# Two-layer trunk of causal attention, state-space mixing and gated feed-forward

A Trainium2 kernel in Tile, and a series of changes to it. Each change is traced through the code, then its result is given.

The kernel keeps the hidden state in eight SBUF tiles `h` and runs two layers of input projection, attention, state-space branch, output projections and a gated feed-forward block. Weights are loaded by DMA into `raw` and split into `hi` and `lo` parts, and `product` sums three matmuls per 128-row block in each half of a PSUM tile. Generators weave the state-space preparation and the state-space branch into the projections, the attention and the feed-forward block. Tagged pools hand out slots for operand pairs, temporaries, weights and PSUM accumulators, and a "prep" or "side" pool is opened and closed around the state-space work. No semaphore is written by hand: the framework records every tile access and places the waits between engines, DMAs and reused slots.

## The inputs

The reference program's inputs, by name, type and shape:

~~~text
x: float32 [1, 512, 1024]
meta_tokens: float32 [16, 1024]
norm_mix_g: float32 [2, 1024]
w_in: float32 [2, 1024, 1216]
q_norm_g: float32 [2, 384]
w_uq: float32 [2, 384, 768]
kv_norm_g: float32 [2, 256]
w_ukv: float32 [2, 256, 1024]
ssm_a_re: float32 [2, 32, 64]
ssm_a_im: float32 [2, 32, 64]
ssm_log_dt: float32 [2, 32]
ssm_b_re: float32 [2, 32, 64, 16]
ssm_b_im: float32 [2, 32, 64, 16]
ssm_c_re: float32 [2, 32, 16, 64]
ssm_c_im: float32 [2, 32, 16, 64]
ssm_d: float32 [2, 512]
w_glu: float32 [2, 512, 512]
attn_out_g: float32 [2, 512]
ssm_out_g: float32 [2, 512]
w_o: float32 [2, 1024, 1024]
norm_ffn_g: float32 [2, 1024]
w_gate: float32 [2, 1024, 2816]
w_up: float32 [2, 1024, 2816]
w_down: float32 [2, 2816, 1024]
final_norm_g: float32 [1024]
~~~

## The kernel

This version passes the check below.

~~~python
import math
from contextlib import ExitStack
import numpy as np
import concourse.bass as bass
import concourse.tile as tile
from concourse import mybir
from concourse._compat import with_exitstack
F32 = mybir.dt.float32
F32R = mybir.dt.float32r
BF16 = mybir.dt.bfloat16
I32 = mybir.dt.int32
AF = mybir.ActivationFunctionType
ALU = mybir.AluOpType
AX = mybir.AxisListType
D = 1024
SEQ = 512
DEPTH = 2
NM = 16
L = SEQ + NM
HALF = L // 2
NH = 4
G = 32
HC = 16
CT = 8
PAIRS = 15
SINGLES = 5
NC = L // CT
FFN = 2816
NHT = FFN // 128
EPS = 1e-6
SCALE = 1.0 / math.sqrt(192.0)
FFN_PHASES = (7, 7, 8)
WEAVE = ((3, 2, 2), (1, 1, 1))
MAGIC = 12582912.0
GLU_FIRST = (0, 1)
WIN = ([0, 1, 2, 3, 4, 5, 6, 7, 8, 9], [4, 5, 0, 7, 8, 9, 6, 1, 2, 3])
LATER = (0, 0)
ON = dict(sq="V", pn="V", klo="V", qlo="V", tab=("V", "P"), X="V", C="P", ptlo="V", vlo="V", rv="V", fv="V", rot="V", rot2="V", sub="V",
          gelu="V", smlo="V", split="V", wmix="P", small="V", ropem="V")
WC = 1024
SW = 528
TW = 72
MW = 1024 + 8 * TW
GAIN = {}
_c = 0
for _n, _k in (("mix", 8), ("q", 3), ("kv", 2), ("attn", 4), ("ssm", 4), ("ffn", 8), ("d", 4)):
    GAIN[_n] = (_c, _k)
    _c += _k
GAINS_L = _c
GAINS = GAINS_L * DEPTH + 8
@with_exitstack
def trunk(ctx: ExitStack, tc: tile.TileContext, A, out, dbg=None):
    nc = tc.nc
    dbg = dbg or {}
    def pool(name, bufs=1, **kw):
        return ctx.enter_context(tc.tile_pool(name=name, bufs=bufs, **kw))
    cp, wp, pp = pool("cp"), pool("wp", 2), pool("pp", PAIRS)
    sp, np_ = pool("sp", SINGLES), pool("np", 8)
    ps, ps1 = pool("ps", 2, space=bass.MemoryType.PSUM), pool("ps1", 1, space=bass.MemoryType.PSUM)
    dp = pool("dp", space=bass.MemoryType.DRAM)
    V, S, P, T = nc.vector, nc.scalar, nc.gpsimd, nc.tensor
    E_ = {"V": V, "P": P, "S": S}
    def on(k, i=None):
        v = ON[k]
        return E_[v[i % len(v)] if i is not None else v]
    def pair(name):
        return pp.tile([128, 2, L], F32R, tag="pair", name=name)
    def single(name):
        return sp.tile([128, L], F32, tag="single", name=name)
    scope = {}
    def enter(n):
        leave()
        scope["cm"] = tc.tile_pool(name=f"{n}{len(mats)}", bufs=1)
        scope["p"] = scope["cm"].__enter__()
    def leave():
        if "cm" in scope:
            scope.pop("cm").__exit__(None, None, None)
    def side(tag, w, bufs, name=None, dt=F32):
        return scope["p"].tile([128, w], dt, tag=tag, name=name or tag, bufs=bufs)
    def wide(name):
        return sp.tile([128, 1360], F32, tag="wide", name=name, bufs=2)
    third, turn = {}, [0]
    def psum(attention):
        if third:
            third["cm"].__exit__(None, None, None)
        third["cm"] = tc.tile_pool(name=f"th{turn[0]}", bufs=2 if attention else 1, space=bass.MemoryType.PSUM)
        third["p"], third["att"] = third["cm"].__enter__(), attention
    def acc2(name="acc"):
        turn[0] += 1
        p = third["p"] if turn[0] % 3 == 0 and not third["att"] else ps
        return p.tile([128, 2, 512], F32, tag="acc", name=name)
    def acc1(name):
        return third["p"].tile([128, 512], F32, tag="att", name=name)
    def halves(ap):
        return ap.rearrange("p (a b) -> p a b", a=2)
    def pv(p, w=HALF):
        return p[:, :, 0:w]
    def dump(name, ap):
        if name in dbg:
            nc.sync.dma_start(dbg[name], ap)
    def tt(e, o, a, b, op):
        e.tensor_tensor(out=o, in0=a, in1=b, op=op)
    def mul(e, o, a, b):
        tt(e, o, a, b, ALU.mult)
    psum(False)
    h = []
    for k in range(8):
        t = cp.tile([128, L], F32, name=f"h{k}")
        nc.sync.dma_start(t, A["hT"][:, k, :])
        h.append(t)
    cst = cp.tile([128, 514], F32, name="cst")
    nc.scalar.dma_start(cst, A["cst"])
    gains = cp.tile([128, GAINS], F32, name="gains")
    nc.scalar.dma_start(gains, A["gains"])
    ident, ones = cst[:, 0:128], cst[:, 128:256]
    swap, sneg, spos = cst[:, 384:512], cst[:, 512:513], cst[:, 513:514]
    rope = cp.tile([128, 2 * L], F32, name="rope")
    nc.scalar.dma_start(rope, A["rope"])
    rcos, rsin = rope[:, 0:L], rope[:, L:2 * L]
    identb = cp.tile([128, 128], BF16, name="identb")
    maskb = cp.tile([128, 128], BF16, name="maskb")
    S.copy(identb, ident)
    S.copy(maskb, cst[:, 256:384])
    def gain(l, n, k):
        c, _ = GAIN[n]
        c += l * GAINS_L + k
        return gains[:, c:c + 1]
    def wload(src, lo_on=V):
        n = src.shape[-1]
        raw = wp.tile([128, WC], F32, tag="raw", name="raw", bufs=3)
        nc.sync.dma_start(raw[:, :n], src)
        hi = wp.tile([128, WC], F32R, tag="whi", name="whi")
        lo = wp.tile([128, WC], F32R, tag="wlo", name="wlo")
        S.copy(hi[:, :n], raw[:, :n])
        tt(lo_on, lo[:, :n], raw[:, :n], hi[:, :n].bitcast(F32), ALU.subtract)
        return hi, lo
    def product(acc, w, off, xs, cols=(0, L)):
        c0, hw = cols[0], (cols[1] - cols[0]) // 2
        hi, lo = w
        n = len(xs)
        for k, x in enumerate(xs):
            c = slice(off + k * 128, off + (k + 1) * 128)
            for j, (wt, xi) in enumerate(((hi, 0), (hi, 1), (lo, 0))):
                for a in range(2):
                    T.matmul(acc[:, a, 0:hw], wt[:, c], x[:, xi, c0 + a * hw:c0 + (a + 1) * hw],
                             start=k == 0 and j == 0, stop=k == n - 1 and j == 2)
    def linear(xs, src, evac, lo_on=V, ms=None, cols=lambda m: (0, L)):
        K = len(xs)
        per = src.shape[-1] // (K * 128)
        late = None
        for c in range(src.shape[0]) if ms is None else ms:
            w = wload(src[c], lo_on)
            for i in range(per):
                acc = acc2()
                product(acc, w, i * K * 128, xs, cols(c * per + i))
                if late is not None:
                    evac(*late)
                late = c * per + i, acc
                yield
        evac(*late)
        yield
    def run(g):
        for _ in g:
            pass
    def split(dst, src, scale=None, E=None):
        hi, lo = dst
        if scale is None:
            S.copy(hi, src)
            tt(E or V, lo, src, hi.bitcast(F32), ALU.subtract)
        else:
            S.activation(hi, src, AF.Copy, scale=scale)
            (E or V).scalar_tensor_tensor(out=lo, in0=src, scalar=scale, in1=hi.bitcast(F32), op0=ALU.mult, op1=ALU.subtract)
    class Squares:
        def __init__(self, on=V, cols=(0, L)):
            self.acc, self.on, self.cols = None, on, cols
        def add(self, src, spare=False):
            c = slice(*self.cols)
            t = src if spare else single("sq")
            S.activation(t[:, c], src[:, c], AF.Square)
            if self.acc is None:
                self.acc = t
            else:
                tt(self.on, self.acc[:, c], self.acc[:, c], t[:, c], ALU.add)
    def rsqrt(y, t, m):
        V.tensor_single_scalar(out=t.bitcast(I32), in_=m.bitcast(I32), scalar=1, op=ALU.logical_shift_right)
        V.tensor_scalar(out=y.bitcast(I32), in0=t.bitcast(I32), scalar1=-1, scalar2=0x5F3759DF, op0=ALU.mult, op1=ALU.add)
        for _ in range(3):
            mul(V, t, y, y)
            V.scalar_tensor_tensor(out=t, in0=t, scalar=-0.5, in1=m, op0=ALU.mult, op1=ALU.mult)
            V.scalar_tensor_tensor(out=y, in0=t, scalar=1.5, in1=y, op0=ALU.add, op1=ALU.mult)
    def blocks(cols):
        c0, c1 = cols
        return [(c0, c0 + 16)] * ((c1 - c0) % 128 > 0) + [(c, c + 128) for c in range(c0 + (c1 - c0) % 128, c1, 128)]
    def rnorm(squares, n, eps=EPS):
        bl, sq, r = blocks(squares.cols), squares.acc, sp.tile([128, L], F32, tag="nr", name="nr", bufs=3)
        k = len(bl)
        w = np_.tile([128, 15], F32, tag="nw", name="nw", bufs=3)
        m, t, y = (w[:, i * 5:i * 5 + k] for i in range(3))
        acc = ps1.tile([128, 512], F32, tag="norm", name="nacc")
        for i, (a, b) in enumerate(bl):
            T.matmul(acc[:, i:i + 1], sq[:, a:a + 128], ones[:, 0:1], start=True, stop=True)
        V.tensor_scalar(out=m, in0=acc[:, 0:k], scalar1=1.0 / n, scalar2=eps, op0=ALU.mult, op1=ALU.add)
        rsqrt(y, t, m)
        for js in (range(0, k - 2), range(k - 2, k)):
            p = ps1.tile([128, 512], F32, tag="norm", name="nrb")
            c0, c1 = bl[js[0]][0], bl[js[-1]][1]
            for j in js:
                a, b = bl[j]
                d = np_.tile([128, 128], F32, tag="diag", name="diag", bufs=2)
                d = d[0:b - a, 0:b - a]
                e = y[0:b - a, j:j + 1]
                if j % 2:
                    V.tensor_scalar(out=d, in0=ident[0:b - a, 0:b - a], scalar1=e, scalar2=None, op0=ALU.mult)
                else:
                    S.activation(d, ident[0:b - a, 0:b - a], AF.Copy, scale=e)
                T.matmul(p[:, a - c0:b - c0], ones[0:b - a, :], d, start=True, stop=True)
            if js[0]:
                V.tensor_copy(r[:, c0:c1], p[:, 0:c1 - c0])
            else:
                S.copy(r[:, c0:c1], p[:, 0:c1 - c0])
        return r, y
    NL = G
    prm, mats = {}, {}
    def small(name):
        return side("small", NL, 24, name)
    def prep_small(l):
        E = on("small")
        raw = side("ssmp", 3 * NL, 1)
        nc.scalar.dma_start(raw, A["ssmp"][l])
        lr, li, ldt = small("lr"), raw[:, NL:2 * NL], raw[:, 2 * NL:3 * NL]
        E.tensor_scalar(out=lr, in0=raw[:, 0:NL], scalar1=-1e-4, scalar2=None, op0=ALU.min)
        def rnd(o, x, c):
            E.tensor_scalar(out=o, in0=x, scalar1=c, scalar2=MAGIC, op0=ALU.mult, op1=ALU.add)
            E.tensor_scalar(out=o, in0=o, scalar1=-MAGIC, scalar2=None, op0=ALU.add)
        def stt(o, a, s, b, op0, op1):
            E.scalar_tensor_tensor(out=o, in0=a, scalar=s, in1=b, op0=op0, op1=op1)
        def exp(o, x):
            n, r, s = small("n"), small("r"), small("s")
            xc = small("xc")
            E.tensor_scalar(out=xc, in0=x, scalar1=-87.0, scalar2=88.0, op0=ALU.max, op1=ALU.min)
            rnd(n, xc, 1.4426950408889634)
            stt(r, n, -0.693359375, xc, ALU.mult, ALU.add)
            stt(r, n, 2.12194440e-4, r, ALU.mult, ALU.add)
            E.tensor_scalar(out=s, in0=r, scalar1=1.0 / 5040, scalar2=None, op0=ALU.mult)
            for c in (1.0 / 720, 1.0 / 120, 1.0 / 24, 1.0 / 6, 0.5, 1.0):
                stt(s, s, c, r, ALU.add, ALU.mult)
            e = side("int", NL, 2, "e", I32)
            E.tensor_scalar(out=n, in0=n, scalar1=127.0, scalar2=None, op0=ALU.add)
            V.tensor_copy(e, n)
            V.tensor_single_scalar(out=e, in_=e, scalar=23, op=ALU.logical_shift_left)
            stt(o, s, 1.0, e.bitcast(F32), ALU.add, ALU.mult)
        dt, mag, x, th = small("dt"), small("mag"), small("x"), small("th")
        exp(dt, ldt)
        yield
        mul(E, x, lr, dt)
        exp(mag, x)
        yield
        mul(E, th, li, dt)
        k, r, z, s, c = (small(n) for n in ("k", "r", "z", "s", "c"))
        rnd(k, th, 2.0 / math.pi)
        stt(r, k, -1.5703125, th, ALU.mult, ALU.add)
        stt(r, k, -4.837512969970703125e-4, r, ALU.mult, ALU.add)
        stt(r, k, -7.54978995489188216e-8, r, ALU.mult, ALU.add)
        mul(E, z, r, r)
        E.tensor_scalar(out=s, in0=z, scalar1=-1.9515295891e-4, scalar2=None, op0=ALU.mult)
        for v in (8.3321608736e-3, -1.6666654611e-1):
            stt(s, s, v, z, ALU.add, ALU.mult)
        stt(s, s, 1.0, r, ALU.add, ALU.mult)
        E.tensor_scalar(out=c, in0=z, scalar1=2.443315711809948e-5, scalar2=None, op0=ALU.mult)
        for v in (-1.388731625493765e-3, 4.166664568298827e-2, -0.5):
            stt(c, c, v, z, ALU.add, ALU.mult)
        E.tensor_scalar(out=c, in0=c, scalar1=1.0, scalar2=None, op0=ALU.add)
        yield
        m, am, b = small("m"), small("am"), small("b")
        rnd(m, k, 0.25)
        stt(m, m, -4.0, k, ALU.mult, ALU.add)
        stt(am, m, -1.0, m, ALU.mult, ALU.max)
        E.tensor_scalar(out=b, in0=am, scalar1=-1.0, scalar2=2.0, op0=ALU.mult, op1=ALU.add)
        mul(E, b, b, m)
        E.tensor_scalar(out=am, in0=am, scalar1=-1.0, scalar2=1.0, op0=ALU.mult, op1=ALU.add)
        cs, sn, t = small("cs"), small("sn"), small("t")
        mul(E, cs, am, c)
        mul(E, t, b, s)
        tt(E, cs, cs, t, ALU.subtract)
        mul(E, sn, am, s)
        mul(E, t, b, c)
        tt(E, sn, sn, t, ALU.add)
        yield
        pw = side("pw", 18 * NL, 1)
        pr, pi = (x.rearrange("p (t g) -> p t g", t=9) for x in (pw[:, 0:9 * NL], pw[:, 9 * NL:18 * NL]))
        E.memset(pr[:, 0], 1.0)
        E.memset(pi[:, 0], 0.0)
        mul(E, pr[:, 1], mag, cs)
        mul(E, pi[:, 1], mag, sn)
        tq = side("tq", 4 * NL, 1)
        tq = tq.rearrange("p (t g) -> p t g", t=4)
        def cmul(re, im, d, n, a0, br, bi):
            br, bi = (x.unsqueeze(1).to_broadcast([128, n, NL]) for x in (br, bi))
            t1 = tq[:, 0:n]
            dr, di, ar, ai = re[:, d:d + n], im[:, d:d + n], re[:, a0:a0 + n], im[:, a0:a0 + n]
            mul(E, dr, ar, br)
            mul(E, t1, ai, bi)
            tt(E, dr, dr, t1, ALU.subtract)
            mul(E, di, ar, bi)
            mul(E, t1, ai, br)
            tt(E, di, di, t1, ALU.add)
        cmul(pr, pi, 2, 1, 1, pr[:, 1], pi[:, 1])
        cmul(pr, pi, 3, 2, 1, pr[:, 2], pi[:, 2])
        cmul(pr, pi, 5, 4, 1, pr[:, 4], pi[:, 4])
        yield
        nr, den, u = small("nr"), small("den"), small("u")
        CR, CI = small("CR"), small("CI")
        ni = pi[:, 1]
        E.tensor_scalar(out=nr, in0=pr[:, 1], scalar1=-1.0, scalar2=None, op0=ALU.add)
        mul(E, den, lr, lr)
        mul(E, u, li, li)
        tt(E, den, den, u, ALU.add)
        V.reciprocal(out=den, in_=den)
        mul(E, CR, nr, lr)
        mul(E, u, ni, li)
        tt(E, CR, CR, u, ALU.add)
        mul(E, CR, CR, den)
        mul(E, CI, ni, lr)
        mul(E, u, nr, li)
        tt(E, CI, CI, u, ALU.subtract)
        mul(E, CI, CI, den)
        cc = side("cc", 3 * NL, 1)
        CRk, CIn, CIp = (cc[:, i * NL:(i + 1) * NL] for i in range(3))
        V.tensor_copy(CRk, CR)
        E.tensor_scalar(out=CIn, in0=CI, scalar1=sneg, scalar2=None, op0=ALU.mult)
        E.tensor_scalar(out=CIp, in0=CI, scalar1=spos, scalar2=None, op0=ALU.mult)
        pf = side("pf", 16 * NL, 1)
        prr, pir = (x.rearrange("p (t g) -> p t g", t=8) for x in (pf[:, 0:8 * NL], pf[:, 8 * NL:16 * NL]))
        for j in range(8):
            S.copy(prr[:, j], pr[:, 7 - j])
            S.activation(pir[:, j], pi[:, 7 - j], AF.Copy, scale=sneg)
        S.activation(pr, pr, AF.Copy, scale=spos)
        S.activation(pi, pi, AF.Copy, scale=-1.0)
        yield
        mag8 = cp.tile([128, NL], F32, tag="mag8", name="mag8", bufs=DEPTH)
        mul(E, mag8, mag, mag)
        mul(E, mag8, mag8, mag8)
        mul(E, mag8, mag8, mag8)
        def square(dr, di, ar, ai):
            q = small("q")
            mul(E, q, ai, ai)
            mul(E, dr, ar, ar)
            tt(E, dr, dr, q, ALU.subtract)
            stt(di, ar, 2.0, ai, ALU.mult, ALU.mult)
        def power2(a, n):
            for i in range(n):
                b2 = small("e0"), small("e1")
                square(*b2, *a)
                a = b2
            return a
        lo_ = side("el", 16 * NL, 1)
        hi_ = side("eh", 18 * NL, 1)
        lo = [x.rearrange("p (t g) -> p t g", t=8) for x in (lo_[:, 0:8 * NL], lo_[:, 8 * NL:16 * NL])]
        hi = [x.rearrange("p (t g) -> p t g", t=9) for x in (hi_[:, 0:9 * NL], hi_[:, 9 * NL:18 * NL])]
        a = power2((cs, sn), 3)
        E.tensor_scalar(out=a[1], in0=a[1], scalar1=sneg, scalar2=None, op0=ALU.mult)
        for x, n in ((lo, 3), (hi, 4)):
            E.memset(x[0][:, 0], 1.0)
            E.memset(x[1][:, 0], 0.0)
            for i in range(n):
                w = 1 << i
                if w > 1 or i == 0:
                    V.tensor_copy(x[0][:, w], a[0])
                    V.tensor_copy(x[1][:, w], a[1])
                if w > 1 and w < 8:
                    cmul(x[0], x[1], w + 1, w - 1, 1, *a)
                a = power2(a, 1) if not (n == 4 and i == 3) else a
            yield
        prm["mag8", l] = mag8
        prm.update(prr=prr, pir=pir, CR=CRk, CIn=CIn, CIp=CIp, prs=pr, pim=pi, lo=lo, hi=hi)
    def prep_tables(l, q, ea, eb):
        gs = slice(q * 8, q * 8 + 8)
        def big(ap, ax, n):
            return ap[:, :, gs].rearrange("p t g -> p g t").unsqueeze(ax).to_broadcast([128, 8, 9, 8])
        hi = [big(x, 3, 9) for x in prm["hi"]]
        lo = [big(x, 2, 8) for x in prm["lo"]]
        v = lambda ap: ap.rearrange("p (g a b) -> p g a b", g=8, b=8)
        dst = [dp.tile([128, MW], F32, name=f"mat{l}_{q * 2 + i}") for i in range(2)]
        for x in (0, 1):
            E = ea if ea is eb else on('tab', x)
            t, c = (side("tab", 8 * TW, 3, n) for n in ("tab", "tabt"))
            mul(E, v(t), hi[0], lo[x])
            mul(E, v(c), hi[1], lo[1 - x])
            tt(E, t, t, c, ALU.add if x else ALU.subtract)
            for i in range(2):
                nc.sync.dma_start(dst[i][:, 1024 + x * 4 * TW:1024 + (x + 1) * 4 * TW], t[:, i * 4 * TW:(i + 1) * 4 * TW])
            yield
        for i in range(2):
            mats[l, q * 2 + i] = dst[i]
    def prep_mats(l, u, ea, eb):
        g0 = u * 4
        gs = slice(g0, g0 + 4)
        raw = side("bc", 448, 1)
        nc.scalar.dma_start(raw[:, 0:256], A["ssmbc"][l, u])
        b1, b2, c1, c2 = (raw[:, i * 64:(i + 1) * 64].rearrange("p (g h) -> p g h", g=4) for i in range(4))
        def bh(ap):
            return ap[:, gs].unsqueeze(2).to_broadcast([128, 4, HC])
        bb1, bb2, t = (raw[:, i * 64:(i + 1) * 64].rearrange("p (g h) -> p g h", g=4) for i in (4, 5, 6))
        for o, x, y, ci in ((bb1, b1, b2, "CIn"), (bb2, b2, b1, "CIp")):
            mul(ea, o, x, bh(prm["CR"]))
            mul(ea, t, y, bh(prm[ci]))
            tt(ea, o, o, t, ALU.add)
        yield
        def power(E, dst, tmp, x1, x2, p1, p2, n):
            def bt(ap):
                return ap.unsqueeze(2).to_broadcast([128, 4, n, HC])
            def bp(ap):
                return ap[:, :, gs].rearrange("p t g -> p g t").unsqueeze(3).to_broadcast([128, 4, n, HC])
            mul(E, dst, bt(x1), bp(p1))
            mul(E, tmp, bt(x2), bp(p2))
            tt(E, dst, dst, tmp, ALU.add)
        v4 = lambda ap: ap.rearrange("p (g t h) -> p g t h", g=4, h=HC)
        X, tmp = side("X", 512, 2), side("X", 512, 2, "Xt")
        power(ea if ea is eb else on('X', u), v4(X), v4(tmp), bb1, bb2, prm["prr"], prm["pir"], 8)
        pt = ps1.tile([128, 512], F32, tag="one", name="pt")
        for g in range(4):
            T.transpose(pt[:, g * 128:(g + 1) * 128], X[:, g * 128:(g + 1) * 128], ident)
        XT = tmp
        S.copy(XT, pt)
        nc.sync.dma_start(mats[l, u][:, 0:512], XT)
        yield
        C, tmp = side("C", 576, 3), side("C", 576, 3, "Ct")
        power(eb if ea is eb else on('C', u), v4(C), v4(tmp), c1, c2, prm["prs"], prm["pim"], 9)
        nc.sync.dma_start(mats[l, u][:, 512:1024].rearrange("p (g w) -> p g w", g=4),
                          C.rearrange("p (g w) -> p g w", g=4)[:, :, 16:144])
        pk = ps1.tile([128, 512], F32, tag="one", name="pk")
        for g in range(4):
            T.matmul(pk[0:16, g * 128:(g + 1) * 128], bb1[:, g, :], C[:, g * 144:g * 144 + 128], start=True, stop=True)
        i = u % 2
        if i == 0:
            prm["K"] = side("K", 8 * 128, 1)[0:16].rearrange("p (g w) -> p g w", w=128)
            prm["Kd"] = dp.tile([128, 8 * 128], F32, name=f"k{l}_{u}")
            nc.sync.dma_start(prm["Kd"], A["zero"])
        K, dst = prm["K"], prm["Kd"]
        S.copy(K[:, i * 4:i * 4 + 4], pk[0:16].rearrange("p (g w) -> p g w", g=4))
        mats["k", l, u] = dst[:, i * 512:(i + 1) * 512]
        yield
        if i == 1:
            for j in range(8):
                nc.sync.dma_start(dst[j * 16:(j + 1) * 16].rearrange("p (g w) -> p g w", w=128)[:, :, j * 16:128],
                                  K[:, :, 0:128 - 16 * j])
            yield
    def prep(l, ea, eb):
        yield from prep_small(l)
        for q in range(4):
            yield from prep_quarter(l, q, ea, eb)
    def prep_quarter(l, q, ea, eb):
        yield from prep_tables(l, q, ea, eb)
        for u in range(2):
            yield from prep_mats(l, q * 2 + u, ea, eb)
    class Normed:
        def __init__(self, l, n, cols=(0, L)):
            self.l, self.n, self.xs, self.r = l, n, [], None
            self.sq = Squares(cols=cols)
        def add(self, k):
            if self.n is not None:
                x = pair("x")
                c = slice(*self.sq.cols)
                split((x[:, 0, c], x[:, 1, c]), h[k][:, c], gain(self.l, self.n, k))
                self.xs.append(x)
            self.sq.add(h[k])
        def R(self):
            if self.r is None:
                self.r = rnorm(self.sq, D)[0]
            return self.r
    gc = lambda ap: ap.rearrange("p (g c) -> p g c", c=NC)
    def ssm_states(l, u, ud):
        q, hf = divmod(u, 2)
        U = side("U", HALF, 3)
        nc.sync.dma_start(gc(U), ud[q].rearrange("j (h g) c -> (j h) g c", h=HC)[:, hf * 4:hf * 4 + 4, :])
        mat = side("mat", MW, 2)
        nc.sync.dma_start(mat, mats[l, u])
        xt, c8, tab = mat[:, 0:512], mat[:, 512:1024], mat[:, 1024:MW]
        ct, st = (tab[:, x * 4 * TW:(x + 1) * 4 * TW].rearrange("p (g c) -> p g c", c=TW)[:, :, 0:NC] for x in range(2))
        va = ps1.tile([128, 512], F32, tag="one", name="va")
        for i in range(4):
            T.matmul(va[:, i * NC:(i + 1) * NC], xt[:, i * 128:(i + 1) * 128], U[:, i * NC:(i + 1) * NC], start=True, stop=True)
        va = gc(va[:, 0:HALF])
        yield
        v, t = side("v", HALF, 3), side("v", HALF, 3, "vt")
        for b in (0, 64):
            o = 64 - b
            mul(V, gc(t)[o:o + 64], va[b:b + 64], st[b:b + 64])
        mul(V, gc(v), va, ct)
        tt(V, v, v, t, ALU.add)
        sv = side("S", HALF, 3)
        z, s3 = gc(t), gc(sv)
        for i in range(4):
            g = u * 4 + i
            m8 = prm["mag8", l][:, g:g + 1].to_broadcast([128, NC])
            V.tensor_tensor_scan(z[:, i], m8, gc(v)[:, i], 0.0, ALU.mult, ALU.add)
        yield
        for b in (0, 64):
            o = 64 - b
            mul(on('rot', u), gc(v)[o:o + 64], z[b:b + 64], st[b:b + 64])
        mul(on('rot2', u), ct, z, ct)
        P.memset(s3[:, :, 0:1], 0.0)
        tt(on('sub', u), s3[:, :, 1:NC], ct[:, :, 0:NC - 1], gc(v)[:, :, 0:NC - 1], ALU.subtract)
        yield
        return U, sv, c8
    def ssm_out(l, u, U, sv, c8, yd):
        q, hf = divmod(u, 2)
        s = 2 if l == DEPTH - 1 else 0
        n = NC - s
        mt = side("mt", 512, 2)
        mt3 = mt.rearrange("p (g w) -> p g w", g=4)
        nc.sync.dma_start(mt, mats["k", l, u])
        ya = ps1.tile([128, 512], F32, tag="one", name="ya")
        for i in range(4):
            o, c = slice(i * n, (i + 1) * n), slice(i * NC + s, (i + 1) * NC)
            T.matmul(ya[:, o], mt3[:, i, :], U[:, c], start=True, stop=False)
            T.matmul(ya[:, o], c8[:, i * 128:(i + 1) * 128], sv[:, c], start=False, stop=True)
        ys = side("ys", HALF, 1)
        S.copy(ys[:, 0:4 * n], ya[:, 0:4 * n])
        nc.sync.dma_start(yd[q].rearrange("j (h g) c -> (j h) g c", h=HC)[:, hf * 4:hf * 4 + 4, :],
                          ys[:, 0:4 * n].rearrange("p (g c) -> p g c", c=n))
        yield
    def ssm_gelu(l, q, ud, yd, G2):
        s = 2 if l == DEPTH - 1 else 0
        n = CT * (NC - s)
        y, t = side("y", L, 1)[:, 0:n], side("u2", L, 4)[:, 0:n]
        nc.sync.dma_start(y.rearrange("p (j c) -> p j c", j=CT), yd[q].rearrange("j p c -> p j c"))
        nc.sync.dma_start(t.rearrange("p (j c) -> p j c", j=CT), ud[q].rearrange("j p c -> p j c")[:, :, s:NC])
        V.scalar_tensor_tensor(out=y, in0=t, scalar=gain(l, "d", q), in1=y, op0=ALU.mult, op1=ALU.add)
        S.activation(t, y, AF.Square)
        S.activation(t, t, AF.Copy, scale=0.044715, bias=1.0)
        mul(on('gelu'), t, t, y)
        S.activation(t, t, AF.Tanh, scale=math.sqrt(2.0 / math.pi))
        V.scalar_tensor_tensor(out=t, in0=t, scalar=1.0, in1=y, op0=ALU.add, op1=ALU.mult)
        G2.append(t)
        if n == L:
            dump(f"g{l}_{q}", t)
        yield
    def ssm(l, ud, yd, G2):
        st = {}
        def states(u):
            st[u] = yield from ssm_states(l, u, ud)
        for i in range(10):
            gens = []
            if i < 8:
                gens.append(states(i))
            if 1 <= i <= 8:
                gens.append(ssm_out(l, i - 1, *st.pop(i - 1), yd))
            if i >= 3 and i % 2 == 1:
                gens.append(ssm_gelu(l, (i - 3) // 2, ud, yd, G2))
            while gens:
                for g in list(gens):
                    if next(g, gens) is gens:
                        gens.remove(g)
                    yield
    def layer(l, nin, nout, nxt):
        R = nin.R
        c0 = NM if l == DEPTH - 1 else 0
        W, hw = L - c0, (L - c0) // 2
        nat, own = (c0, L), slice(c0, L)
        cq, ckv = [None] * 3, [None] * 2
        kr = pair("kr")
        sqq, sqkv = Squares(on('sq'), nat), Squares(on('sq'))
        def rope_to(dst, src, c):
            E, w = on("ropem"), (L - c.start) // 2
            acc, sw = acc2("swp"), single("sw")
            for a in range(2):
                T.matmul(acc[:, a, 0:w], swap, src[:, c.start + a * w:c.start + (a + 1) * w], start=True, stop=True)
            tt(V, halves(sw[:, c]), pv(acc, w), halves(rsin[:, c]), ALU.mult)
            mul(E, src[:, c], src[:, c], rcos[:, c])
            tt(E, src[:, c], src[:, c], sw[:, c], ALU.add)
            split((dst[:, 0, c], dst[:, 1, c]), src[:, c], E=E)
        ud = [dp.tile([CT, 128, NC], F32, name=f"ud{l}_{q}") for q in range(4)]
        yd = [dp.tile([CT, 128, W // CT], F32, name=f"yd{l}_{q}") for q in range(4)]
        Rn = {}
        def factors():
            for n, sq, cnt, k in (("kv", sqkv, 256, ckv), ("q", sqq, 384, cq)):
                if n not in Rn and None not in k:
                    Rn[n] = rnorm(sq, cnt)
        def ev_in(m, acc):
            factors()
            if m < 4:
                u = single("u")
                perm = "p a (c j) -> p a c j"
                tt(V, u.rearrange("p (j a c) -> p a c j", a=2, j=CT), pv(acc).rearrange(perm, j=CT),
                   halves(R()).rearrange(perm, j=CT), ALU.mult)
                nc.sync.dma_start(ud[m].rearrange("j p c -> p j c"), u.rearrange("p (j c) -> p j c", j=CT))
                dump(f"u{l}_{m}", u)
                return
            t = single("z")
            c = slice(0, L) if m < 7 else own
            tt(V, halves(t[:, c]), pv(acc, (L - c.start) // 2), halves(R()[:, c]), ALU.mult)
            if m == 6:
                rope_to(kr, t, c)
                return
            if m < 6:
                i, xs2, sq, g = m - 4, ckv, sqkv, "kv"
            else:
                i, xs2, sq, g = m - 7, cq, sqq, "q"
            x = pair("c" + g)
            split((x[:, 0, c], x[:, 1, c]), t[:, c], gain(l, g, i))
            sq.add(t, True)
            xs2[i] = x
        def step(g, n=1):
            for _ in range(n):
                p = tc.cur_priority
                tc.cur_priority = p + LATER[l]
                next(g, None)
                tc.cur_priority -= LATER[l]
        ra, rb, rc = WEAVE[l]
        first = prep(0, V, P) if l == 0 else iter(())
        att_cm = tc.tile_pool(name=f"att{l}", bufs=1)
        att = att_cm.__enter__()
        if l == 0:
            enter("prep")
        for m, _ in enumerate(linear(nin.xs, A["w_in"][l], ev_in, P, WIN[l], cols=lambda m: (0, L) if m < 7 else nat)):
            if m == 0:
                nin.R()
            step(first, ra)
        G2 = []
        def chain():
            yield from first
            enter("side")
            yield from ssm(l, ud, yd, G2)
        sd = chain()
        psum(True)
        factors()
        (Rkv, rv), (Rq, _) = Rn["kv"], Rn["q"]
        tt0 = [0, 16, 144, 272, 400]
        kn, qn, qr = [None] * 4, [None] * 4, [None] * 2
        def ev_k(m, acc):
            t = single("z")
            tt(V, halves(t), pv(acc), halves(Rkv), ALU.mult)
            kn[m] = pair("k")
            split((kn[m][:, 0], kn[m][:, 1]), t, E=on('klo'))
        def ev_q(m, acc):
            t = single("z")
            tt(V, halves(t[:, own]), pv(acc, hw), halves(Rq[:, own]), ALU.mult)
            x = pair("q")
            if m % 3 == 2:
                rope_to(x, t, own)
                qr[m // 3] = x
            else:
                split((x[:, 0, own], x[:, 1, own]), t[:, own], E=on('qlo'))
                qn[m // 3 * 2 + m % 3] = x
        vs = {}
        def values_of(hp):
            wv = wload(A["w_uv"][l, hp], P)
            for i in range(5):
                n = 16 if i == 0 else 128
                pvv = acc1("pvv")[:, 0:256]
                for k in range(2):
                    for j, (xi, wt) in enumerate(((0, wv[0]), (0, wv[1]), (1, wv[0]))):
                        T.matmul(pvv, ckv[k][:, xi, tt0[i]:tt0[i] + 128], wt[:, k * 256:(k + 1) * 256],
                                 start=k == 0 and j == 0, stop=k == 1 and j == 2)
                x = att.tile([128, 2, 256], F32R, tag="v", name="v", bufs=6)
                split((x[0:n, 0], x[0:n, 1]), pvv[0:n], rv[0:n, i:i + 1])
                vs[hp, i] = x
                yield
        def qkv(hp):
            yield from linear(ckv, A["w_uk"][l], ev_k, P, (hp,))
            yield from linear(cq, A["w_uq"][l], ev_q, P, range(hp * 3, hp * 3 + 3), lambda m: nat)
        am, sqa = [], Squares(P, nat)
        ends = [16, 144, 272, 400, 528]
        first_q = 1 if c0 else 0
        def scores(hd, Ps):
            rows = slice(64 * (hd % 2), 64 * (hd % 2) + 64)
            Pw, off = wide("P"), 0
            for i in range(first_q, 5):
                n, w = (16 if i == 0 else 128), ends[i]
                acc = acc2("sc") if i == 4 else acc1("sc").unsqueeze(1)
                spans = [(0, 0, max(256, w))] if i < 4 else [(0, 0, HALF), (1, HALF, HALF)]
                qs = slice(tt0[i], tt0[i] + 128)
                for a, s0, sn in spans:
                    o, ks = acc[:, a, 0:sn], slice(s0, s0 + sn)
                    for j, (qi, ki) in enumerate(((0, 0), (0, 1), (1, 0))):
                        T.matmul(o, qn[hd][:, qi, qs], kn[hd][:, ki, ks], start=j == 0, stop=False)
                        T.matmul(o, qr[hd // 2][rows, qi, qs], kr[rows, ki, ks], start=False,
                                 stop=j == 2 and i == 4 and a == 0)
                dg = acc[:, 0, 0:16] if i == 0 else acc[:, 0, w - 128:w] if i < 4 else acc[:, 1, 136:264]
                mw = 16 if i == 0 else 128
                T.matmul(dg, identb, maskb[:, 0:mw], start=False, stop=True)
                sv = acc[0:n, 0, 0:w] if i < 4 else acc[0:n, :, 0:HALF]
                Pi = Pw[:, off:off + w]
                off += w
                po = Pi[0:n, 0:w] if i < 4 else halves(Pi)[0:n]
                st3 = np_.tile([128, 4], F32, tag="st", name="st")
                V.tensor_reduce(out=st3[0:n, 0:1], in_=sv, axis=AX.X if i < 4 else AX.XY, op=ALU.max)
                V.tensor_scalar(out=st3[0:n, 1:2], in0=st3[0:n, 0:1], scalar1=-SCALE, scalar2=None, op0=ALU.mult)
                S.activation(po, sv, AF.Exp, bias=st3[0:n, 1:2], scale=SCALE, accum_out=st3[0:n, 2:3])
                V.reciprocal(out=st3[0:n, 3:4], in_=st3[0:n, 2:3])
                if ON["pn"] == "S":
                    S.activation(Pi[0:n, 0:w], Pi[0:n, 0:w], AF.Copy, scale=st3[0:n, 3:4])
                else:
                    on("pn").tensor_scalar(out=Pi[0:n, 0:w], in0=Pi[0:n, 0:w], scalar1=st3[0:n, 3:4], scalar2=None, op0=ALU.mult)
                Ps[i] = Pi
                yield
        def values(hd, Ps):
            tiles = [att.tile([128, 2, L], F32R, tag="PT", name="PT", bufs=4) for _ in range(4)]
            PT = [tiles[0], tiles[1], tiles[2], tiles[3], tiles[3]]
            base = [0, 0, 128, 0, 384]
            P.memset(tiles[2][:, :, 0:128].bitcast(F32), 0.0)
            P.memset(tiles[3][:, :, 256:384].bitcast(F32), 0.0)
            for j in range(5):
                sn, s0 = (16 if j == 0 else 128), tt0[j]
                x = PT[j]
                b0 = base[j]
                pt = acc2("ptr").rearrange("p a b -> p (a b)") if j == 0 and not c0 else acc1("ptr")
                for i in range(max(j, first_q), 5):
                    n = 16 if i == 0 else 128
                    c = 512 if i == 0 else (i - max(j, 1)) * 128
                    T.transpose(pt[0:sn, c:c + n], Ps[i][0:n, s0:s0 + sn], ident[0:n, 0:n])
                w = (L if not c0 else 512) if j == 0 else 128 * (5 - j)
                split((x[0:sn, 0, b0:b0 + w], x[0:sn, 1, b0:b0 + w]), pt[0:sn, 0:w])
                yield
            acc = acc2("pvo")
            for a in range(2):
                js = range(3) if a == 0 else range(5)
                for j in js:
                    sn = 16 if j == 0 else 128
                    w = 272 if j == 0 and a == 1 and not c0 else 256
                    c = a * 256 - (256 if j == 3 else 0)
                    for z, (vi, pi) in enumerate(((0, 0), (0, 1), (1, 0))):
                        T.matmul(acc[:, a, 0:w], vs[hd // 2, j][0:sn, vi, hd % 2 * 128:hd % 2 * 128 + 128], PT[j][0:sn, pi, c:c + w],
                                 start=j == 0 and z == 0, stop=j == js[-1] and z == 2)
            ao = single("ao")
            S.copy(halves(ao[:, 16:528]), acc[:, :, 0:256])
            if not c0:
                S.copy(ao[:, 0:16], acc[:, 1, 256:272])
                dump(f"ao{l}_{hd}", ao)
            x = pair("am")
            split((x[:, 0, own], x[:, 1, own]), ao[:, own], gain(l, "attn", hd), on('smlo'))
            sqa.add(ao, True)
            am.append(x)
            yield
        def weave(*gens):
            gens = list(gens)
            while gens:
                for g in list(gens):
                    if next(g, gens) is gens:
                        gens.remove(g)
                step(sd, rc)
        Ps = [{} for _ in range(NH)]
        for _ in qkv(0):
            step(sd, rb)
        weave(scores(0, Ps[0]), values_of(0))
        weave(scores(1, Ps[1]), qkv(1))
        weave(values(0, Ps[0]))
        weave(scores(2, Ps[2]))
        weave(values(1, Ps[1]))
        weave(scores(3, Ps[3]))
        weave(values_of(1))
        weave(values(2, Ps[2]))
        weave(values(3, Ps[3]))
        while next(sd, sd) is not sd:
            pass
        psum(False)
        sm, sqs = [], Squares(P, (0, W))
        def ev_glu(m, acc):
            th, g2 = (single(x)[:, 0:W] for x in ("gl", "g2"))
            S.activation(halves(th), pv(acc, hw), AF.Tanh, scale=0.25)
            V.scalar_tensor_tensor(out=g2, in0=th, scalar=1.0, in1=G2[m], op0=ALU.add, op1=ALU.mult)
            x = pair("sm")
            split((x[:, 0, 0:W], x[:, 1, 0:W]), g2, gain(l, "ssm", m), on('smlo'))
            sqs.add(g2, True)
            sm.append(x)
        Ra = []
        def ev_attn(m, acc):
            if not Ra:
                Ra.append(rnorm(sqa, 512)[0])
            t = single("wo")
            tt(V, halves(t[:, own]), pv(acc, hw), halves(Ra[0][:, own]), ALU.mult)
            tt(P, h[m][:, own], h[m][:, own], t[:, own], ALU.add)
        Rs = []
        def ev_ssm(m, acc):
            if not Rs:
                Rs.append(rnorm(sqs, 512, 16 * EPS)[0][:, 0:W])
            t = single("wo")[:, 0:W]
            tt(V, halves(t), pv(acc, hw), halves(Rs[0]), ALU.mult)
            hv = h[m][:, own].rearrange("p (c j) -> p j c", j=CT)
            tt(V, hv, hv, t.rearrange("p (j c) -> p j c", j=CT), ALU.add)
            nf.add(m)
        nf = Normed(l, "ffn", nat)
        def glu():
            gs = []
            for t in G2:
                gs.append(pair("gs"))
                split((gs[-1][:, 0, 0:W], gs[-1][:, 1, 0:W]), t)
            run(linear(gs, A["w_glu"][l], ev_glu, P, cols=lambda m: (0, W)))
            leave()
            att_cm.__exit__(None, None, None)
        if GLU_FIRST[l]:
            glu()
        run(linear(am, A["w_oa"][l], ev_attn, V, cols=lambda m: nat))
        if not GLU_FIRST[l]:
            glu()
        run(linear(sm, A["w_os"][l], ev_ssm, V, cols=lambda m: (0, W)))
        for k in range(8):
            dump(f"hm{l}_{k}", h[k])
        R2 = []
        def ev_up(i, ga, ua, hid):
            if not R2:
                R2.append(single("R2")[:, own])
                S.activation(R2[0], nf.R()[:, own], AF.Copy, scale=0.5)
            gt = wide("g")
            g, th = gt[:, 0:W], gt[:, L:L + W]
            tt(V, halves(g), pv(ga, hw), halves(nf.R()[:, own]), ALU.mult)
            S.activation(th, g, AF.Tanh, scale=0.5)
            V.scalar_tensor_tensor(out=g, in0=th, scalar=1.0, in1=g, op0=ALU.add, op1=ALU.mult)
            tt(V, halves(th), pv(ua, hw), halves(R2[0]), ALU.mult)
            mul(V, g, g, th)
            x = pair("hid")
            split((x[:, 0, own], x[:, 1, own]), g)
            hid.append(x)
        if l + 1 < DEPTH:
            enter("prep")
        t0 = 0
        for ph in FFN_PHASES:
            hid = []
            last = t0 + ph == NHT
            for i in range(t0, t0 + ph):
                wg = wload(A["w_gate"][l, i])
                ga = acc2("ga")
                product(ga, wg, 0, nf.xs, nat)
                nf.R()
                wu = wload(A["w_up"][l, i])
                ua = acc2("ua")
                product(ua, wu, 0, nf.xs, nat)
                ev_up(i, ga, ua, hid)
                step(nxt, 2)
            for m in range(8):
                w = wload(A["w_down"][l, m][:, t0 * 128:(t0 + ph) * 128])
                acc = acc2("da")
                product(acc, w, 0, hid, nat)
                hv = halves(h[m][:, own])
                tt(V, hv, pv(acc, hw), hv, ALU.add)
                if last:
                    nout.add(m)
            t0 += ph
        run(nxt)
        leave()
        for k in range(8):
            dump(f"hf{l}_{k}", h[k])
    norms_in = [Normed(0, "mix"), Normed(1, "mix"), Normed(None, None, (NM, L))]
    for k in range(8):
        norms_in[0].add(k)
    for l in range(DEPTH):
        layer(l, norms_in[l], norms_in[l + 1], prep(l + 1, P, P) if l + 1 < DEPTH else iter(()))
    r = norms_in[DEPTH].R()
    for k in range(8):
        o = single("o")
        V.scalar_tensor_tensor(out=o[:, NM:], in0=h[k][:, NM:], scalar=gains[:, GAINS_L * DEPTH + k:GAINS_L * DEPTH + k + 1],
                               in1=r[:, NM:], op0=ALU.mult, op1=ALU.mult)
        nc.sync.dma_start(out[:, k, :], o[:, NM:])
    third["cm"].__exit__(None, None, None)
def _tiles(w, per):
    l, k, m = w.shape
    k, m = k // 128, m // 128
    w = w.reshape(l, k, 128, m // per, per, 128).transpose(0, 3, 2, 4, 1, 5)
    return np.ascontiguousarray(w).reshape(l, m // per, 128, per * k * 128)
def _constants():
    cst = np.zeros((128, 514), np.float32)
    cst[:, 0:128] = np.eye(128)
    cst[:, 128:256] = 1.0
    cst[:, 256:384] = np.where(np.arange(128)[None, :] <= np.arange(128)[:, None], 0.0, -1e30)
    cst[:, 384:512] = np.eye(128)[np.arange(128) ^ 32]
    cst[:, 512] = np.where(np.arange(128) < 64, -1.0, 1.0)
    cst[:, 513] = -cst[:, 512]
    inv = (1.0 / (np.float32(10000.0) ** (np.arange(0, 64, 2, dtype=np.float32) / np.float32(64)))).astype(np.float32)
    ang = np.arange(L, dtype=np.float32)[:, None] * inv[None, :]
    c, s = np.cos(ang).T, np.sin(ang).T
    rope = np.concatenate([np.concatenate([c, c, c, c]), np.concatenate([-s, s, -s, s])], axis=1).astype(np.float32)
    return cst, np.ascontiguousarray(rope)
def _layout(i):
    perm = np.arange(512).reshape(4, 8, 16).transpose(0, 2, 1).reshape(-1)
    a = {}
    h0 = np.concatenate([i["meta_tokens"], i["x"][0]], axis=0)
    a["hT"] = np.ascontiguousarray(h0.T.reshape(8, 128, L).transpose(1, 0, 2))
    w = i["w_in"]
    kr = w[:, :, 640:704]
    cols = np.concatenate([w[:, :, 704:][:, :, perm], w[:, :, 384:640], kr, kr, w[:, :, 0:384]], axis=2)
    a["w_in"] = _tiles(cols, 1)
    q = i["w_uq"].reshape(DEPTH, 384, 4, 192)
    cols = np.concatenate(
        [q[:, :, g:g + 2, c:c + n].reshape(DEPTH, 384, 2 * n) for g in (0, 2) for c, n in ((0, 128), (128, 64))], axis=2)
    a["w_uq"] = _tiles(cols, 1)
    kv = i["w_ukv"].reshape(DEPTH, 256, 4, 256)
    a["w_uk"] = _tiles(np.ascontiguousarray(kv[..., :128]).reshape(DEPTH, 256, 512), 2)
    v = kv[..., 128:].reshape(DEPTH, 2, 128, 2, 256)
    a["w_uv"] = v.transpose(0, 3, 2, 1, 4).reshape(DEPTH, 2, 128, 512)
    a["w_glu"] = _tiles(i["w_glu"][:, perm][:, :, perm], 2)
    a["w_oa"] = _tiles(i["w_o"][:, :512], 2)
    a["w_os"] = _tiles(i["w_o"][:, 512:][:, perm], 2)
    a["w_gate"] = _tiles(i["w_gate"], 1)
    a["w_up"] = _tiles(i["w_up"], 1)
    a["w_down"] = _tiles(i["w_down"], 1)
    def col(v, k):
        return v.reshape(k, 128).T
    g = []
    for l in range(DEPTH):
        g += [col(i["norm_mix_g"][l], 8), col(i["q_norm_g"][l], 3), col(i["kv_norm_g"][l], 2), col(i["attn_out_g"][l], 4),
              col(i["ssm_out_g"][l][perm], 4), col(i["norm_ffn_g"][l], 8), col(i["ssm_d"][l][perm], 4)]
    g.append(col(i["final_norm_g"], 8))
    a["gains"] = np.concatenate(g, axis=1)
    re, im = (np.concatenate([x, x], axis=2).transpose(0, 2, 1) for x in (i["ssm_a_re"], i["ssm_a_im"]))
    dt = np.broadcast_to(i["ssm_log_dt"][:, None, :], (DEPTH, 128, G))
    a["ssmp"] = np.concatenate([re, im, dt], axis=2)
    def gph(x):
        return x.transpose(0, 2, 1, 3).reshape(DEPTH, 64, 8, 64).transpose(0, 2, 1, 3)
    br, bi = gph(i["ssm_b_re"]), gph(i["ssm_b_im"])
    cr, ci = gph(i["ssm_c_re"].transpose(0, 1, 3, 2)), gph(i["ssm_c_im"].transpose(0, 1, 3, 2))
    top = np.concatenate([br, bi, cr, ci], axis=3)
    bot = np.concatenate([bi, br, ci, cr], axis=3)
    a["ssmbc"] = np.concatenate([top, bot], axis=2)
    a["cst"], a["rope"] = _constants()
    a["zero"] = np.zeros((128, 1024), np.float32)
    return {k: np.ascontiguousarray(v) for k, v in a.items()}
def build(arrays, debug=()):
    import concourse.bacc as bacc
    nc = bacc.Bacc("TRN2", target_bir_lowering=False, num_devices=1)
    A = {k: nc.dram_tensor(k, v.shape, mybir.dt.from_np(v.dtype), kind="ExternalInput").ap() for k, v in arrays.items()}
    out = nc.dram_tensor("out", [128, 8, SEQ], F32, kind="ExternalOutput").ap()
    dbg = {n: nc.dram_tensor("dbg_" + n, [128, L], F32, kind="ExternalOutput").ap() for n in debug}
    with tile.TileContext(nc, schedule_with_timeline_sim=True) as tc:
        trunk(tc, A, out, dbg)
    return nc
def kernel(**inputs):
    from concourse.bass_utils import run_bass_kernel_spmd
    arrays = _layout({k: np.asarray(v) for k, v in inputs.items()})
    nc = build(arrays)
    r = run_bass_kernel_spmd(nc, [arrays], core_ids=[0])
    o = r.results[0]["out"]
    return np.ascontiguousarray(o.transpose(2, 1, 0)).reshape(1, SEQ, D)
~~~

## The check

Each version is built for the chip and then run in the instruction-level simulator with its race detector on. The run must end, and the outputs must be finite and agree with the reference within bounds. A version can fail by a data race (a PSUM bank conflict among them), a semaphore race, a deadlock, NaN or inf, wrong values, a read of memory that it has not written, or a refusal by the build. The simulator fills memory that was never written with NaN and refuses most reads of bytes that still belong to an earlier tile. Tile gives a tile its slot at its first write; tiles of one tag take their slots in the order in which the code first writes them, while other ready work may be reordered; a deadlock over slots is found when the kernel is built.

## Change 1, to the kernel above

~~~diff
--- before.py
+++ after.py
@@ -30,11 +30,11 @@
 EPS = 1e-6
 SCALE = 1.0 / math.sqrt(192.0)
 FFN_PHASES = (7, 7, 8)
-WEAVE = ((3, 2, 2), (1, 1, 1))
+WEAVE = ((5, 1, 2), (1, 1, 1))
 MAGIC = 12582912.0
-GLU_FIRST = (0, 1)
-WIN = ([0, 1, 2, 3, 4, 5, 6, 7, 8, 9], [4, 5, 0, 7, 8, 9, 6, 1, 2, 3])
-LATER = (0, 0)
+GLU_FIRST = (1, 1)
+WIN = ([7, 8, 9, 4, 5, 6, 0, 1, 2, 3], [0, 1, 2, 3, 4, 5, 6, 7, 8, 9])
+LATER = (300, 0)
 ON = dict(sq="V", pn="V", klo="V", qlo="V", tab=("V", "P"), X="V", C="P", ptlo="V", vlo="V", rv="V", fv="V", rot="V", rot2="V", sub="V",
           gelu="V", smlo="V", split="V", wmix="P", small="V", ropem="V")
 WC = 1024
@@ -55,7 +55,7 @@
     def pool(name, bufs=1, **kw):
         return ctx.enter_context(tc.tile_pool(name=name, bufs=bufs, **kw))
     cp, wp, pp = pool("cp"), pool("wp", 2), pool("pp", PAIRS)
-    sp, np_ = pool("sp", SINGLES), pool("np", 8)
+    sp, vp, np_ = pool("sp", SINGLES), pool("vp", 6), pool("np", 8)
     ps, ps1 = pool("ps", 2, space=bass.MemoryType.PSUM), pool("ps1", 1, space=bass.MemoryType.PSUM)
     dp = pool("dp", space=bass.MemoryType.DRAM)
     V, S, P, T = nc.vector, nc.scalar, nc.gpsimd, nc.tensor
@@ -75,6 +75,7 @@
     def leave():
         if "cm" in scope:
             scope.pop("cm").__exit__(None, None, None)
+            scope.clear()
     def side(tag, w, bufs, name=None, dt=F32):
         return scope["p"].tile([128, w], dt, tag=tag, name=name or tag, bufs=bufs)
     def wide(name):
@@ -383,7 +384,7 @@
         dst = [dp.tile([128, MW], F32, name=f"mat{l}_{q * 2 + i}") for i in range(2)]
         for x in (0, 1):
             E = ea if ea is eb else on('tab', x)
-            t, c = (side("tab", 8 * TW, 3, n) for n in ("tab", "tabt"))
+            t, c = (side(f"tab{x}", 8 * TW, 2, n) for n in ("tab", "tabt"))
             mul(E, v(t), hi[0], lo[x])
             mul(E, v(c), hi[1], lo[1 - x])
             tt(E, t, t, c, ALU.add if x else ALU.subtract)
@@ -415,7 +416,7 @@
             mul(E, tmp, bt(x2), bp(p2))
             tt(E, dst, dst, tmp, ALU.add)
         v4 = lambda ap: ap.rearrange("p (g t h) -> p g t h", g=4, h=HC)
-        X, tmp = side("X", 512, 2), side("X", 512, 2, "Xt")
+        X, tmp = side("X", 512, 3), side("X", 512, 3, "Xt")
         power(ea if ea is eb else on('X', u), v4(X), v4(tmp), bb1, bb2, prm["prr"], prm["pir"], 8)
         pt = ps1.tile([128, 512], F32, tag="one", name="pt")
         for g in range(4):
@@ -431,19 +432,18 @@
         pk = ps1.tile([128, 512], F32, tag="one", name="pk")
         for g in range(4):
             T.matmul(pk[0:16, g * 128:(g + 1) * 128], bb1[:, g, :], C[:, g * 144:g * 144 + 128], start=True, stop=True)
-        i = u % 2
-        if i == 0:
-            prm["K"] = side("K", 8 * 128, 1)[0:16].rearrange("p (g w) -> p g w", w=128)
-            prm["Kd"] = dp.tile([128, 8 * 128], F32, name=f"k{l}_{u}")
-            nc.sync.dma_start(prm["Kd"], A["zero"])
-        K, dst = prm["K"], prm["Kd"]
-        S.copy(K[:, i * 4:i * 4 + 4], pk[0:16].rearrange("p (g w) -> p g w", g=4))
-        mats["k", l, u] = dst[:, i * 512:(i + 1) * 512]
-        yield
-        if i == 1:
+        if u == 0:
+            prm["K"] = side("K", 16 * 256, 1)[0:16].rearrange("p (g w) -> p g w", w=256)
+            P.memset(prm["K"][:, :, 0:128], 0.0)
+        K, i = prm["K"], u % 4
+        S.copy(K[:, i * 4:i * 4 + 4, 128:256], pk[0:16].rearrange("p (g w) -> p g w", g=4))
+        yield
+        if i == 3:
+            dst = dp.tile([128, 16 * 128], F32, name=f"k{l}_{u}")
             for j in range(8):
-                nc.sync.dma_start(dst[j * 16:(j + 1) * 16].rearrange("p (g w) -> p g w", w=128)[:, :, j * 16:128],
-                                  K[:, :, 0:128 - 16 * j])
+                nc.sync.dma_start(dst[j * 16:(j + 1) * 16].rearrange("p (g w) -> p g w", w=128), K[:, :, 128 - 16 * j:256 - 16 * j])
+            for j in range(4):
+                mats["k", l, u - 3 + j] = dst[:, j * 512:(j + 1) * 512]
             yield
     def prep(l, ea, eb):
         yield from prep_small(l)
@@ -609,8 +609,6 @@
                 tc.cur_priority -= LATER[l]
         ra, rb, rc = WEAVE[l]
         first = prep(0, V, P) if l == 0 else iter(())
-        att_cm = tc.tile_pool(name=f"att{l}", bufs=1)
-        att = att_cm.__enter__()
         if l == 0:
             enter("prep")
         for m, _ in enumerate(linear(nin.xs, A["w_in"][l], ev_in, P, WIN[l], cols=lambda m: (0, L) if m < 7 else nat)):
@@ -621,6 +619,7 @@
         def chain():
             yield from first
             enter("side")
+            scope["u2"] = 1
             yield from ssm(l, ud, yd, G2)
         sd = chain()
         psum(True)
@@ -653,7 +652,7 @@
                     for j, (xi, wt) in enumerate(((0, wv[0]), (0, wv[1]), (1, wv[0]))):
                         T.matmul(pvv, ckv[k][:, xi, tt0[i]:tt0[i] + 128], wt[:, k * 256:(k + 1) * 256],
                                  start=k == 0 and j == 0, stop=k == 1 and j == 2)
-                x = att.tile([128, 2, 256], F32R, tag="v", name="v", bufs=6)
+                x = vp.tile([128, 2, 256], F32R, tag="v", name="v")
                 split((x[0:n, 0], x[0:n, 1]), pvv[0:n], rv[0:n, i:i + 1])
                 vs[hp, i] = x
                 yield
@@ -696,7 +695,7 @@
                 Ps[i] = Pi
                 yield
         def values(hd, Ps):
-            tiles = [att.tile([128, 2, L], F32R, tag="PT", name="PT", bufs=4) for _ in range(4)]
+            tiles = [scope["p"].tile([128, 2, L], F32R, tag="PT", name="PT", bufs=4) for _ in range(4)]
             PT = [tiles[0], tiles[1], tiles[2], tiles[3], tiles[3]]
             base = [0, 0, 128, 0, 384]
             P.memset(tiles[2][:, :, 0:128].bitcast(F32), 0.0)
@@ -745,6 +744,8 @@
             step(sd, rb)
         weave(scores(0, Ps[0]), values_of(0))
         weave(scores(1, Ps[1]), qkv(1))
+        while "u2" not in scope:
+            step(sd)
         weave(values(0, Ps[0]))
         weave(scores(2, Ps[2]))
         weave(values(1, Ps[1]))
@@ -788,7 +789,6 @@
                 split((gs[-1][:, 0, 0:W], gs[-1][:, 1, 0:W]), t)
             run(linear(gs, A["w_glu"][l], ev_glu, P, cols=lambda m: (0, W)))
             leave()
-            att_cm.__exit__(None, None, None)
         if GLU_FIRST[l]:
             glu()
         run(linear(am, A["w_oa"][l], ev_attn, V, cols=lambda m: nat))
@@ -913,7 +913,6 @@
     bot = np.concatenate([bi, br, ci, cr], axis=3)
     a["ssmbc"] = np.concatenate([top, bot], axis=2)
     a["cst"], a["rope"] = _constants()
-    a["zero"] = np.zeros((128, 1024), np.float32)
     return {k: np.ascontiguousarray(v) for k, v in a.items()}
 def build(arrays, debug=()):
     import concourse.bacc as bacc
~~~

The change retunes weave, ordering and priority, moves the `v` tiles to `vp` and the `PT` tiles into `scope["p"]`, and builds the `mats["k", l, u]` blocks from a zero-padded `K`. Two things are to be checked: whether the "side" pool is open with room for `PT` when `values` writes it, and whether every shifted slice of `K` sent to `dst` holds written zeros and current coefficients.

`values` takes four `PT` tiles from `scope["p"]`. In layer 0 `prep` yields 42 times and the input projection makes 11 × 5 = 55 steps, so the first `step(sd, rb)` reaches `enter("side")`; in layer 1 `first` is empty. `while "u2" not in scope:` guards `values(0)`, and the next `leave()` stands in `glu`, after all heads. The side tags sum to 54,912 bytes per partition, `PT` included. The outer pools take 157,856 of the roughly 208 KiB that the Trainium skill's SBUF page gives, leaving about 55,000. The pool is open and fits.

`P.memset(prm["K"][:, :, 0:128], 0.0)` covers all 16 groups, and each `S.copy` writes four groups at 128:256 only. Slice j holds 16j zeros, then 128 − 16j coefficients. At `i == 3` all groups are filled; tracked dependences make the eight stores wait for the copies, and the copy of `u` = 4 wait for the stores. The stores fill every row and column of `dst`, so `mt` loads written, current bytes.

Verdict: it passes the check.

Result: the version passed the check.

## Change 2, on top of change 1

~~~diff
--- before.py
+++ after.py
@@ -128,7 +128,7 @@
         return gains[:, c:c + 1]
     def wload(src, lo_on=V):
         n = src.shape[-1]
-        raw = wp.tile([128, WC], F32, tag="raw", name="raw", bufs=3)
+        raw = wp.tile([128, WC], F32, tag="raw", name="raw", bufs=2)
         nc.sync.dma_start(raw[:, :n], src)
         hi = wp.tile([128, WC], F32R, tag="whi", name="whi")
         lo = wp.tile([128, WC], F32R, tag="wlo", name="wlo")
@@ -193,7 +193,7 @@
         c0, c1 = cols
         return [(c0, c0 + 16)] * ((c1 - c0) % 128 > 0) + [(c, c + 128) for c in range(c0 + (c1 - c0) % 128, c1, 128)]
     def rnorm(squares, n, eps=EPS):
-        bl, sq, r = blocks(squares.cols), squares.acc, sp.tile([128, L], F32, tag="nr", name="nr", bufs=3)
+        bl, sq, r = blocks(squares.cols), squares.acc, single("nr")
         k = len(bl)
         w = np_.tile([128, 15], F32, tag="nw", name="nw", bufs=3)
         m, t, y = (w[:, i * 5:i * 5 + k] for i in range(3))
@@ -293,7 +293,7 @@
         E.memset(pi[:, 0], 0.0)
         mul(E, pr[:, 1], mag, cs)
         mul(E, pi[:, 1], mag, sn)
-        tq = side("tq", 4 * NL, 1)
+        tq = side("tq", 4 * NL, 2)
         tq = tq.rearrange("p (t g) -> p t g", t=4)
         def cmul(re, im, d, n, a0, br, bi):
             br, bi = (x.unsqueeze(1).to_broadcast([128, n, NL]) for x in (br, bi))
~~~

The change cuts `raw` to two buffers, takes the `r` tile of `rnorm` from the shared `single` tag, and gives `tq` a second buffer. Two things are to be checked: whether the five `single` slots cover `R`, `Rkv`, `Rq`, the `Squares` accumulators and the `rope_to` temporaries live together, and whether each `raw` slot is refilled only after both the copy to `hi` and the subtraction into `lo`.

`rnorm` writes `r` into one of five `single` slots after its matmuls have read the `Squares` accumulator. Layer 0 follows `WIN[0]`: 7, 8, 9, 4, 5, 6, then 0 to 3. `ev_in(4)` makes `Rq` and frees the `sqq` accumulator; `ev_in(6)` makes `Rkv` and frees that of `sqkv`. `R` stays for the `u` tiles, so `rope_to(kr, t, c)` meets `R`, `Rq`, `Rkv`, `t` and `sw`: five. Layer 1 meets four there, since `Rq` comes after the projection. `ev_glu` meets four: two accumulators, `gl` and `g2`. `ev_ssm` also meets four: `Rs[0]`, `wo`, an accumulator and a square. The attention needs at most `Rkv`, `Rq`, `z` and `sw` together, and the feed-forward block fewer, since `nf.R()` and `R2` have been read before the squares of `nout` are written. Five slots cover every point.

Each `raw` tile has one writer, the `nc.sync.dma_start`, and two readers, `S.copy` into `hi` and the subtraction into `lo`. Its release depends on both, so the third load waits for the first tile's two reads. Apart from their own load, and for the subtraction the copy into `hi`, those wait only for `whi` and `wlo` slots, freed by products of weights already loaded. No later load is needed, so no circle forms.

Verdict: it passes the check.

Result: the version passed the check.

## Change 3, on top of change 2

~~~diff
--- before.py
+++ after.py
@@ -22,19 +22,19 @@
 G = 32
 HC = 16
 CT = 8
-PAIRS = 15
-SINGLES = 5
+PAIRS = 16
+SINGLES = 7
 NC = L // CT
 FFN = 2816
 NHT = FFN // 128
 EPS = 1e-6
 SCALE = 1.0 / math.sqrt(192.0)
-FFN_PHASES = (7, 7, 8)
+FFN_PHASES = (8, 7, 7)
 WEAVE = ((5, 1, 2), (1, 1, 1))
 MAGIC = 12582912.0
 GLU_FIRST = (1, 1)
-WIN = ([7, 8, 9, 4, 5, 6, 0, 1, 2, 3], [0, 1, 2, 3, 4, 5, 6, 7, 8, 9])
-LATER = (300, 0)
+WIN = ([0, 1, 2, 3, 4, 5, 6, 7, 8, 9],) * 2
+LATER = (1000, 0)
 ON = dict(sq="V", pn="V", klo="V", qlo="V", tab=("V", "P"), X="V", C="P", ptlo="V", vlo="V", rv="V", fv="V", rot="V", rot2="V", sub="V",
           gelu="V", smlo="V", split="V", wmix="P", small="V", ropem="V")
 WC = 1024
@@ -80,18 +80,10 @@
         return scope["p"].tile([128, w], dt, tag=tag, name=name or tag, bufs=bufs)
     def wide(name):
         return sp.tile([128, 1360], F32, tag="wide", name=name, bufs=2)
-    third, turn = {}, [0]
-    def psum(attention):
-        if third:
-            third["cm"].__exit__(None, None, None)
-        third["cm"] = tc.tile_pool(name=f"th{turn[0]}", bufs=2 if attention else 1, space=bass.MemoryType.PSUM)
-        third["p"], third["att"] = third["cm"].__enter__(), attention
     def acc2(name="acc"):
-        turn[0] += 1
-        p = third["p"] if turn[0] % 3 == 0 and not third["att"] else ps
-        return p.tile([128, 2, 512], F32, tag="acc", name=name)
+        return ps.tile([128, 2, 512], F32, tag="acc", name=name)
     def acc1(name):
-        return third["p"].tile([128, 512], F32, tag="att", name=name)
+        return ps1.tile([128, 512], F32, tag="att", name=name, bufs=2)
     def halves(ap):
         return ap.rearrange("p (a b) -> p a b", a=2)
     def pv(p, w=HALF):
@@ -103,7 +95,6 @@
         e.tensor_tensor(out=o, in0=a, in1=b, op=op)
     def mul(e, o, a, b):
         tt(e, o, a, b, ALU.mult)
-    psum(False)
     h = []
     for k in range(8):
         t = cp.tile([128, L], F32, name=f"h{k}")
@@ -396,7 +387,7 @@
     def prep_mats(l, u, ea, eb):
         g0 = u * 4
         gs = slice(g0, g0 + 4)
-        raw = side("bc", 448, 1)
+        raw = side("bc", 448, 2)
         nc.scalar.dma_start(raw[:, 0:256], A["ssmbc"][l, u])
         b1, b2, c1, c2 = (raw[:, i * 64:(i + 1) * 64].rearrange("p (g h) -> p g h", g=4) for i in range(4))
         def bh(ap):
@@ -515,7 +506,7 @@
             o, c = slice(i * n, (i + 1) * n), slice(i * NC + s, (i + 1) * NC)
             T.matmul(ya[:, o], mt3[:, i, :], U[:, c], start=True, stop=False)
             T.matmul(ya[:, o], c8[:, i * 128:(i + 1) * 128], sv[:, c], start=False, stop=True)
-        ys = side("ys", HALF, 1)
+        ys = side("ys", HALF, 2)
         S.copy(ys[:, 0:4 * n], ya[:, 0:4 * n])
         nc.sync.dma_start(yd[q].rearrange("j (h g) c -> (j h) g c", h=HC)[:, hf * 4:hf * 4 + 4, :],
                           ys[:, 0:4 * n].rearrange("p (g c) -> p g c", c=n))
@@ -572,13 +563,7 @@
             split((dst[:, 0, c], dst[:, 1, c]), src[:, c], E=E)
         ud = [dp.tile([CT, 128, NC], F32, name=f"ud{l}_{q}") for q in range(4)]
         yd = [dp.tile([CT, 128, W // CT], F32, name=f"yd{l}_{q}") for q in range(4)]
-        Rn = {}
-        def factors():
-            for n, sq, cnt, k in (("kv", sqkv, 256, ckv), ("q", sqq, 384, cq)):
-                if n not in Rn and None not in k:
-                    Rn[n] = rnorm(sq, cnt)
         def ev_in(m, acc):
-            factors()
             if m < 4:
                 u = single("u")
                 perm = "p a (c j) -> p a c j"
@@ -622,9 +607,8 @@
             scope["u2"] = 1
             yield from ssm(l, ud, yd, G2)
         sd = chain()
-        psum(True)
-        factors()
-        (Rkv, rv), (Rq, _) = Rn["kv"], Rn["q"]
+        Rkv, rv = rnorm(sqkv, 256)
+        Rq, _ = rnorm(sqq, 384)
         tt0 = [0, 16, 144, 272, 400]
         kn, qn, qr = [None] * 4, [None] * 4, [None] * 2
         def ev_k(m, acc):
@@ -755,7 +739,6 @@
         weave(values(3, Ps[3]))
         while next(sd, sd) is not sd:
             pass
-        psum(False)
         sm, sqs = [], Squares(P, (0, W))
         def ev_glu(m, acc):
             th, g2 = (single(x)[:, 0:W] for x in ("gl", "g2"))
@@ -852,7 +835,6 @@
         V.scalar_tensor_tensor(out=o[:, NM:], in0=h[k][:, NM:], scalar=gains[:, GAINS_L * DEPTH + k:GAINS_L * DEPTH + k + 1],
                                in1=r[:, NM:], op0=ALU.mult, op1=ALU.mult)
         nc.sync.dma_start(out[:, k, :], o[:, NM:])
-    third["cm"].__exit__(None, None, None)
 def _tiles(w, per):
     l, k, m = w.shape
     k, m = k // 128, m // 128
~~~

The change fixes the PSUM pools without the `third` pool, computes `Rkv` and `Rq` after the input projection, and adjusts buffer counts, phases, order and priority. Two things are to be checked: whether two `acc` slots serve the tiles `linear` keeps in flight along with `swp` and `sc`, and whether the larger `pp`, `sp`, `bc` and `ys` fit in SBUF beside the open scope pool.

`linear` writes tile m with `product` before `evac(*late)` reads tile m − 1. In the rope case that read is the `tt` into `t`, and the `swp` matmul needs this `t`. Tile m − 1 is therefore free before `swp` is written, and tile m and `swp` hold the two `acc` slots. At a yield at most one late tile is held and `sc` takes the other slot; its `tensor_reduce` and `activation` stand in the same step and need no further `acc` tile. `ga` and `ua` are both read in `ev_up` before the next `ga`. With `norm`, `one` and two `att` tiles this makes the eight banks of the Trainium skill's PSUM page.

The outer pools hold `cp` 24,288, `wp` 24,576, `pp` 16 × 4,224 = 67,584, `sp` 25,664, `vp` 12,288 and `np_` 1,472 bytes per partition, together 155,872. About 57,000 of about 208 KiB remain. "prep" with two `bc` takes 56,064, "side" with two `ys` 55,968, and `enter` closes one before opening the other. Both fit, and 16 pairs cover eight `nf.xs` and eight `hid`.

Verdict: it passes the check.

Result: the version passed the check.
